# A change to a kernel

A Trainium2 kernel in Tile for eight cores. Each change is traced through the code before it is run; then its result is given, and at the end why.

## The inputs

From the reference program:

~~~python
D_MODEL = 1024
BATCH = 1
SEQ = 1024
DEPTH = 1
HEAD_DIM = 64
N_Q_HEADS = 8
N_KV_HEADS = 2
Q_PER_KV = N_Q_HEADS // N_KV_HEADS
ATTN_WIDTH = N_Q_HEADS * HEAD_DIM
KV_WIDTH = N_KV_HEADS * HEAD_DIM
WINDOW = 128
BLOCK = 128
N_BUCKETS = 32
MAX_DISTANCE = 128
SSM_HEAD_DIM = 64
SSM_HEADS = 8
SSM_GROUPS = 2
HEADS_PER_GROUP = SSM_HEADS // SSM_GROUPS
SSM_WIDTH = SSM_HEADS * SSM_HEAD_DIM
D_STATE = 128
CONV_K = 4
CHUNK = 128
XBC_WIDTH = SSM_WIDTH + 2 * SSM_GROUPS * D_STATE
MIX_WIDTH = ATTN_WIDTH + SSM_WIDTH
IN_WIDTH = ATTN_WIDTH + 2 * KV_WIDTH + SSM_WIDTH + XBC_WIDTH + SSM_HEADS
D_FF = -(-8 * D_MODEL // (3 * 256)) * 256
EPS = 1e-6
kernel_name = "hymba_swa_sink_ssd_adaln_block"
_first_inputs = setup_float32
_narrow_inputs = setup_float32
~~~

The reference program's inputs, by name, type and shape, before any split over the cores:

~~~text
x: bfloat16 [1, 1024, 1024]
c: bfloat16 [1, 1024]
ada_w: bfloat16 [1, 1024, 6144]
ada_b: bfloat16 [1, 6144]
norm1: bfloat16 [1, 1024]
w_in: bfloat16 [1, 1024, 2312]
conv_w: bfloat16 [1, 4, 1024]
conv_b: bfloat16 [1, 1024]
dt_bias: bfloat16 [1, 8]
A_log: bfloat16 [1, 8]
D_skip: bfloat16 [1, 8]
sinks: bfloat16 [1, 8]
attn_out_norm: bfloat16 [1, 512]
ssm_out_norm: bfloat16 [1, 512]
w_o: bfloat16 [1, 1024, 1024]
norm2: bfloat16 [1, 1024]
w_gate_up: bfloat16 [1, 1024, 5632]
w_down: bfloat16 [1, 2816, 1024]
rel_bias: bfloat16 [32, 8]
final_norm: bfloat16 [1024]
~~~

## The kernel

This version passes the check below. Parts that the changes do not touch are left out, as marked.

~~~python
from contextlib import ExitStack
import ml_dtypes
import numpy as np
from concourse import bass, mybir
from concourse.libnrt import (
    TRN2_NUM_CORES_PER_NODE as NODE,
    PhysicalAddress,
    get_dma_mask_from_physical,
    logical_to_physical_core_id,
)
I32 = mybir.dt.int32
BF, F16, F32 = mybir.dt.bfloat16, mybir.dt.float16, mybir.dt.float32
F = mybir.ActivationFunctionType
A = mybir.AluOpType
AX = mybir.AxisListType.X
# ... lines 16 to 35 left out
def _consts():
    bf = ml_dtypes.bfloat16
    mats = np.zeros((128, 4 * 128 + 384), np.float32)
# ... lines 39 to 49 left out
    flags = np.zeros((8, 128, 16), np.float32)
# ... lines 51 to 59 left out
        flags[r] = row
# ... lines 61 to 63 left out
def _arms(tc, engines):
    for arm in tc.SwitchCoreId(engines, n=4 * NODE):
# ... lines 66 to 69 left out
        def route(rank, base=base, n4=n4, me=me):
            to = _phys(base + rank, n4)
            pa = PhysicalAddress.from_phys(to)
            return dict(pid=pa.pnc, routing_id=pa.rid, dma_engine_mask=get_dma_mask_from_physical(me, to))
# ... lines 74 to 76 left out
def kernel(tc, ins, outs):
    nc = tc.nc
    V, S, G, T = nc.vector, nc.scalar, nc.gpsimd, nc.tensor
    mats_np, flags_np = _consts()
    mats_d = nc.inline_tensor(mats_np, name="mats_const")
    flags_d = nc.inline_tensor(flags_np, name="flags_const")
    out = outs[0]
    ins = {k: v[:] for k, v in ins.items()}
    EXPLN, TANH, SILU = "natural_log_exp_and_others", "exp_and_others", "silu_and_others"
    ET = mybir.EngineType
    es = ExitStack()
    with es:
        cp = es.enter_context(tc.sbuf_pool(name="cp", bufs=1))
        wk = es.enter_context(tc.sbuf_pool(name="wk", bufs=2))
        pp = es.enter_context(tc.psum_pool(name="pp", bufs=8))
        dp = es.enter_context(tc.tile_pool(name="dp", bufs=1, space=bass.MemoryType.DRAM))
        def ps(shape, dt=F32, name="ps"):
            return pp.tile(shape, dt, name=name, tag="b")
        def ct(shape, dt, name, tag=None):
            return cp.tile(shape, dt, name=name, tag=tag or name)
        def after(a, *bs):
            for b in bs:
                tc.add_manual_dep(
                    a.ins,
                    b.ins.name,
# ... lines 102 to 105 left out
        ag2 = ct([128, 8, 32], F32, "ag2")
        agA = ct([128, 2, 8], F32, "agA")
        agD = ct([128, 8, 4], F32, "agD")
        agT = ct([128, 8, 256], BF, "agT")
        rx = ct([128, 2, 1024], BF, "rx")
        rx2 = ct([128, 2, 1024], BF, "rx2")
        gath = ct([128, 2, 4, 1024], BF, "gath")
        cc = es.enter_context(
# ... lines 114 to 120 stand in the diff
        sems = list(cc.sems)
        sem = sems.pop
        S.preload_act_table_set(EXPLN)
        ada = ct([128, 6144], BF, "ada")
        queue = [nc.sync.dma_start(out=ada[:, 0:2048], in_=ins["ada_w"][0, :, 0:2048])]
        def ld(dst, src, depth=2, gate=None):
            d = nc.sync.dma_start(out=dst, in_=src)
            if len(queue) >= depth:
                after(d, queue[-depth])
            if gate is not None:
                after(d, gate)
            queue.append(d)
        pid = nc.sync.partition_id()
        par = pid % 2
        p0 = pid // 2
        gpar = nc.gpsimd.partition_id() % 2
        vpar = nc.vector.partition_id() % 2
# ... lines 138 to 144 stand in the diff
        nc.scalar.dma_start(out=prA[48:56, :], in_=row(ins["norm1"], 8))
        nc.scalar.dma_start(out=prA[56:64, :], in_=row(ins["norm2"], 8))
        relb = ct([33, 4], BF, "relb")
# ... lines 148 to 159 stand in the diff
        cwx = ins["conv_w"][0, :, bass.ds(gpar * 256, 256)].rearrange("k (u f) -> k u f", u=2)
        G.dma_start(out=prB[0:8, :], in_=cwx)
        cwb = ins["conv_w"][0].rearrange("k (s f) -> k s f", f=256)[:, 2:4, bass.ds(gpar * 128, 128)]
        G.dma_start(out=prB[8:16, :], in_=cwb)
        G.dma_start(out=prB[16:18, :], in_=row(ins["attn_out_norm"], 2))
        G.dma_start(out=prB[18:20, :], in_=row(ins["ssm_out_norm"], 2))
        ident = mats[:, 0:128]
        triu = mats[:, 128:256]
        anti = mats[:, 256:384]
        slow = mats[:, 384:512]
        onehot = mats[0:33, 512:896]
        ones1 = ct([1, 256], BF, "ones1")
        V.memset(ones1[:], 1.0)
        onesf = ct([128, 128], F32, "onesf")
        V.memset(onesf[:], 1.0)
        kz = ct([128, 2, 384], F16, "kz")
# ... lines 176 to 178 left out
        def rstd(dst, ms):
            n = ms.shape[-1]
            l = wk.tile([128, 4], F32, name="lnr")
            S.activation(l[:, 0:n], ms, F.Ln, bias=eps[:])
            S.activation(dst, l[:, 0:n], F.Exp, scale=-0.5)
# ... lines 184 to 194 left out
        cond = ct([128, 1], F16, "cond")
# ... lines 196 to 198 left out
        V.tensor_tensor(cond[:], ce[:], c_in[:], A.mult)
        id16 = ct([128, 128], F16, "id16")
        triuf = ct([128, 128], F32, "triuf")
        V.tensor_copy(id16[:], ident)
        pm = ps([128, 16], name="pm")
        for j in range(16):
            T.matmul(pm[:, j : j + 1], ada[:, j * 128 : j * 128 + 128], cond[:], start=True, stop=True)
        m1 = ct([128, 16], F32, "m1")
        m1_ready = V.tensor_copy(m1[:], pm[:])
        V.tensor_copy(triuf[:], triu)
        s_ = sem()
        n1 = cc.remote_dma_broadcast_einops(ag1[:], m1[:], remote_sem=s_, repeat="R p f -> S p R f")
        cc.wait_inc(s_, n1, acquire=[ag1[:]])
        win = ins["w_in"][0].rearrange("(k p) c -> p k c", p=128)
        wx = ct([128, 8, 512], BF, "wx")
# ... lines 214 to 230 stand in the diff
        ld(wo[:, 2:4, :], wov[bass.ds(par * 256 + 512, 256), :].rearrange("(t p) d -> p t d", p=128))
        wgu_in = ins["w_gate_up"][0].rearrange("(k p) c -> p k c", p=128)
        wg = ct([128, 8, 1408], BF, "wg")
        wu = ct([128, 8, 1408], BF, "wu")
        chunks = [(o, 256) for o in range(0, 1280, 256)] + [(1280, 128)]
        for o, n in chunks:
            ld(wg[:, :, o : o + n], wgu_in[:, :, bass.ds(par * 1408 + o, n)])
            ld(wu[:, :, o : o + n], wgu_in[:, :, bass.ds(par * 1408 + 2816 + o, n)])
        wd = ct([128, 11, 1024], BF, "wd")
        wdv = ins["w_down"][0].rearrange("(t p) d -> p t d", p=128)
        for o, n in ((0, 2), (2, 2), (4, 2), (6, 2), (8, 2), (10, 1)):
            ld(wd[:, o : o + n, :], wdv[:, o : o + n, :])
        fnb = ct([128, 1024], BF, "fnb")
        fn_ap = ins["final_norm"]
        ld(fnb[:], bass.AP(tensor=fn_ap.tensor, offset=fn_ap.offset, ap=[[0, 128], [1, 1024]]))
# ... lines 246 to 251 left out
        pc = ct([128, 64], F32, "pc")
# ... lines 253 to 255 left out
        pcb = ct([128, 20], F32, "pcb")
# ... lines 257 to 259 left out
        G.dma_start(out=fdr[:], in_=fb[:])
        hrow = ct([1, 16], BF, "hrow")
        for n, nm in enumerate(("dt_bias", "A_log", "D_skip", "sinks")):
            G.dma_start(out=hrow[:, 4 * n : 4 * n + 4], in_=ins[nm])
        cbr = ct([1, 512], BF, "cbr")
        G.dma_start(out=cbr[:, 0:256], in_=ins["conv_b"][:, bass.ds(gpar * 256, 256)])
        cbv = ins["conv_b"].rearrange("o (s f) -> o s f", f=256)
        G.dma_start(
            out=cbr[:, 256:512].rearrange("o (s f) -> o s f", s=2), in_=cbv[:, 2:4, bass.ds(gpar * 128, 128)]
        )
        bias = ct([128, 4, 256], BF, "bias")
        fd = fdr[:]
        win_ap = bass.AP(tensor=fd.tensor, offset=fd.offset, ap=[[1, 128], [384, 4], [1, 256]])
        G.dma_start(out=bias[:], in_=win_ap)
        sq = ct([128, 1024], BF, "sq")
        ss = ct([128, 3], F32, "ss")
# ... lines 276 to 286 stand in the diff
            V.tensor_scalar(dgx[:, t, :], ident, rs[:, t : t + 1], None, A.mult)
        mod = ct([128, 48], F32, "mod")
        a1 = ct([128, 8], F32, "a1")
        hT = ct([128, 8, 384], F16, "hT")
        pxt = []
        for k in range(8):
            p_ = ps([128, 384], name="pxt")
            for t in (1, 2, 0):
                o = t * 128
                T.matmul(p_[:, o : o + 128], xt[:, t, k * 128 : k * 128 + 128], dgx[:, t, :], start=True, stop=True)
            pxt.append(p_)
        V.tensor_reduce(mod[:, 0:16], ag1[:].rearrange("p r j -> p j r"), AX, A.add)
        V.tensor_tensor(mod[:, 0:16], mod[:, 0:16], pc[:, 0:16], A.add)
        V.scalar_tensor_tensor(a1[:], mod[:, 8:16], 1.0, pc[:, 48:56], A.add, A.mult)
        for k in range(8):
            if k % 2 == 0:
# ... lines 303 to 314 stand in the diff
                V.tensor_copy(xbT[:, u, 0:259], px[u][:])
            G.tensor_scalar(xbT[:, u, 0:3], xbT[:, u, 0:3], flags[:, 1:2], None, A.mult)
        pdt = ps([128, 8], name="pdt")
        for j in range(2):
            for k in range(8):
                T.matmul(
                    pdt[:, 4 * j : 4 * j + 4],
                    hT[:, k, 128 + j * 128 : 256 + j * 128],
                    wz[:, k, 256:260],
# ... lines 324 to 326 left out
        phb = ps([128, 16], name="phb")
        T.matmul(phb[:], ones1[:, 0:128], hrow[:], start=True, stop=True)
# ... lines 329 to 332 left out
        S.activation(ea[:], alg, F.Exp)
        def b2(ap):
            return ap.unsqueeze(1).to_broadcast([128, 2, 4])
# ... lines 336 to 338 left out
        V.tensor_tensor(jr(dtr[:]), jr(pdt[:]), b2(dtb), A.add)
        ax = ct([128, 8], F32, "ax")
        V.scalar_tensor_tensor(ax[:], dtr[:], -1.0, dtr[:], A.mult, A.max)
        S.activation(ax[:], ax[:], F.Exp, scale=-1.0)
        S.activation(ax[:], ax[:], F.Ln, bias=1.0)
        S.preload_act_table_set(TANH)
        V.tensor_scalar(cbr[:], cbr[:], 0.5, None, A.mult)
        dt_ = ct([128, 8], F32, "dt_")
# ... lines 347 to 356 stand in the diff
        acs = ct([128, 16], F32, "acs")
        V.tensor_copy(acs[:], pa[:])
# ... lines 359 to 375 stand in the diff
        nD = cc.remote_dma_broadcast_einops(agD[:], Dp[:], remote_sem=s_, repeat="R p f -> S p R f")
        cc.wait_inc(s_, nD, acquire=[agD[:]])
        dtd = ct([128, 12], F32, "dtd")
# ... lines 379 to 404 stand in the diff
        ssA = ct([128, 2], F32, "ssA")
        at = [{}, {}]
        def scores(j):
            a = at[j]
            a["mx"] = wk.tile([128, 4], F32, name="mx")
            a["esk"] = wk.tile([128, 4], F32, name="esk")
            a["rsum"] = wk.tile([128, 4], F32, name="rsum")
            a["s"] = []
            for u in range(2):
                p_ = ps([128, 2, 256], name="pscore")
                a["s"].append(p_)
                for e in range(2):
                    h = 2 * u + e
                    T.matmul(
                        p_[:, e, :],
                        qT[:, u, j * 128 : j * 128 + 128],
                        kz[:, e, j * 128 : j * 128 + 256],
                        start=True,
                        stop=False,
                    )
                    if j == 0:
                        T.matmul(p_[:, e, 0:128], anti, bias0[:, h, :], start=False, stop=False)
                        T.matmul(p_[:, e, 128:256], anti, bias[:, h, 128:256], start=False, stop=True)
                    else:
                        T.matmul(p_[:, e, :], anti, bias[:, h, :], start=False, stop=True)
        def rowmax(j):
            a = at[j]
            for u in range(2):
                V.tensor_reduce(a["mx"][:, 2 * u : 2 * u + 2], a["s"][u][:], AX, A.max)
            V.tensor_tensor(a["mx"][:], a["mx"][:], snk, A.max)
            V.tensor_tensor(a["esk"][:], snk, a["mx"][:], A.subtract)
            V.tensor_scalar(a["mx"][:], a["mx"][:], -1.0, None, A.mult)
        def probs(j):
            a = at[j]
            a["P"] = wk.tile([128, 4, 256], F16, name="Pm", tag="a")
            for h in range(4):
                S.activation(
                    a["P"][:, h, :],
                    a["s"][h // 2][:, h % 2, :],
                    F.Exp,
                    bias=a["mx"][:, h : h + 1],
                    accum_out=a["rsum"][:, h : h + 1],
                )
            S.activation(a["esk"][:], a["esk"][:], F.Exp)
        def ptrans(j):
            a = at[j]
            ppt = ps([128, 8, 128], F16, "ppt")
            for h in range(4):
                for s_ in range(2):
                    T.transpose(ppt[:, 2 * h + s_, :], a["P"][:, h, s_ * 128 : s_ * 128 + 128], id16[:])
            a["PT"] = wk.tile([128, 8, 128], F16, name="PT", tag="b")
            V.tensor_copy(a["PT"][:, 0:4, :], ppt[:, 0:4, :])
            S.activation(a["PT"][:, 4:8, :], ppt[:, 4:8, :], F.Copy)
            V.tensor_tensor(a["rsum"][:], a["rsum"][:], a["esk"][:], A.add)
            V.reciprocal(a["rsum"][:], a["rsum"][:])
        def pvalue(j):
            a = at[j]
            po = ps([128, 4, 64], name="po")
            for h in range(4):
                for s_ in range(2):
                    T.matmul(po[:, h, :], a["PT"][:, 2 * h + s_, :], vt[:, j + s_, :], start=s_ == 0, stop=s_ == 1)
            V.tensor_tensor(hv(ya[:, j, :]), po[:], b64(a["rsum"][:]), A.mult)
            sj = wk.tile([128, 256], BF, name="sj")
            S.activation(sj[:], ya[:, j, :], F.Square, scale=512 ** -0.5, accum_out=ssA[:, j : j + 1])
# ... lines 469 to 479 stand in the diff
        S.activation(Br, ptB[:], F.Copy)
        ptx = ps([128, 2, 256], BF, "ptx")
        for u in range(2):
            for j in range(2):
                T.transpose(ptx[:, j, u * 128 : u * 128 + 128], xcT[:, u, j * 128 : j * 128 + 128], ident)
# ... lines 485 to 490 stand in the diff
        Tm = ct([128, 256], BF, "Tm")
        V.tensor_copy(Tm[:], pT[:])
# ... lines 493 to 516 stand in the diff
        yd = ct([128, 2, 256], F32, "yd")
        dI = ct([128, 4, 128], BF, "dI")
        def ssd_mats(j):
# ... lines 520 to 526 stand in the diff
            T.matmul(pcb_[:], xcT[:, 2, cs], xcT[:, 3, cs], start=True, stop=True)
            cbm = wk.tile([128, 128], BF, name="cbm")
            V.tensor_tensor(cbm[:], pcb_[:], triu, A.mult)
            V.tensor_tensor(W[:, j], L[:], cbm[:].unsqueeze(1).to_broadcast([128, 4, 128]), A.mult)
        def ssd_y(j):
            py = ps([128, 256], name="py")
            for r in range(4):
                o = slice(r * 64, r * 64 + 64)
# ... lines 535 to 549 stand in the diff
        fl4 = lambda c_: flags[:, c_ : c_ + 3].unsqueeze(2).to_broadcast([128, 3, 4])
        V.tensor_tensor(De[:], agDq[:, 0:3, bass.ds(vpar, 1), :].rearrange("p q g f -> p q (g f)"), fl4(2), A.mult)
        V.tensor_tensor(De[:], De[:], fl4(5), A.add)
        V.tensor_copy(wts[:, 0], fl4(2))
        V.tensor_tensor(wts[:, 0, 1, :], wts[:, 0, 1, :], De[:, 2, :], A.mult)
        V.tensor_tensor(De[:, 1, :], De[:, 1, :], De[:, 2, :], A.mult)
        V.tensor_tensor(wts[:, 0, 0, :], wts[:, 0, 0, :], De[:, 1, :], A.mult)
        V.tensor_tensor(wts[:, 1], wts[:, 0], cd[:, 0, :].unsqueeze(1).to_broadcast([128, 3, 4]), A.mult)
        yT = ct([128, 2, 4, 128], BF, "yT")
        agTq = agT[:].rearrange("p (q g) f -> p q g f", g=2)
        def carry(j):
# ... lines 561 to 580 stand in the diff
                T.matmul(pyo[:], xcT[:, 3, cs], S0[:], start=True, stop=False)
            for q in range(3):
                T.matmul(pyo[:], xcT[:, 3, cs], mst[:, j, q, :], start=(q == 0 and j == 0), stop=q == 2)
            yg = wk.tile([128, 256], F32, name="yg", tag="c")
# ... lines 585 to 644 stand in the diff
                p_ = ps([128, 512], name="pw")
# ... lines 646 to 675 stand in the diff
            dg = wk.tile([128, 128], F16, name="dg")
# ... lines 677 to 695 stand in the diff
            n = min(2, 11 - i0)
            pgu = ps([128, 2, 2, 128], name="pgu")
            for i in range(n):
                for w_, wt in ((0, wg), (1, wu)):
                    for k in range(8):
                        T.matmul(
                            pgu[:, w_, i, :],
                            wt[:, k, (i0 + i) * 128 : (i0 + i) * 128 + 128],
                            h2T[:, k, rows],
                            start=k == 0,
                            stop=k == 7,
                        )
            sg = wk.tile([128, 2, 128], F32, name="sg", tag="c")
# ... lines 709 to 732 stand in the diff
            ss_ = [sem() for _ in groups]
            for r, route, incoming in _arms(tc, [ET.Pool, ET.SP]):
                p_, g_ = r // 2, r % 2
                mine = next(i for i, q in enumerate(groups) if p_ in q)
                dst = gath[:, j, p_, g_ * 512 : g_ * 512 + 512]
                cc.remote_dma(dst, yo[:, j, g_, :], remote_sem=ss_[mine], **route(0))
                if r == 0:
                    for s_, q in zip(ss_, groups):
                        lo, hi = q[0], q[-1] + 1
# ... lines 742 to 763 stand in the diff
        ffn_up(0, 4)
        ffn_up(0, 6)
        ffn_in2(1)
        for i0 in (8, 10):
            ffn_up(0, i0)
# ... lines 769 to 783 stand in the diff
~~~

## The check

Each version is built for the chip and then run in the instruction-level simulator with its race detector on. The run must end, and the outputs must be finite and agree with the reference within bounds. A version can fail by a data race, a semaphore race, a deadlock, NaN or inf, wrong values, a read of memory that it has not written, or a refusal by the build. The simulator fills memory that was never written with NaN and refuses most reads of bytes that still belong to an earlier tile. Tile gives a tile its slot at its first write; tiles of one tag take their slots in the order in which the code first writes them, while other ready work may be reordered; a deadlock over slots is found when the kernel is built.

## Change 1, to the kernel above

~~~diff
--- before.py
+++ after.py
@@ -114,7 +114,7 @@
             tc.collective(
                 replica_groups=[list(range(8))],
                 shared_outs=[ag1[:], ag2[:], agA[:], agD[:], agT[:], rx[:], rx2[:], gath[:]],
-                sems=18,
+                sems=24,
             )
         )
         es.enter_context(tc.manual_schedule(engines={ET.PE, ET.Activation, ET.DVE, ET.Pool}))
@@ -138,7 +138,6 @@
         c_in = ct([128, 1], BF, "c_in")
         nc.scalar.dma_start(out=c_in[:], in_=ins["c"].rearrange("o (p f) -> p (o f)", f=1))
         mats = ct([128, 896], BF, "mats")
-        nc.scalar.dma_start(out=mats[:], in_=mats_d[:, :])
         row = lambda ap, n: ap.rearrange("o (r f) -> (o r) f", r=n)
         prA = ct([64, 128], BF, "prA")
         nc.scalar.dma_start(out=prA[0:48, :], in_=row(ins["ada_b"], 48))
@@ -148,12 +147,10 @@
         V.memset(relb[:], 1.0)
         nc.scalar.dma_start(out=relb[0:32, :], in_=ins["rel_bias"])
         xt = ct([128, 3, 1024], BF, "xt")
-        ld(
-            xt[:, 1:3, :],
-            ins["x"][0, bass.ds(p0 * 256, 256), :].rearrange("(t p) d -> p t d", p=128),
-            4,
-        )
-        ld(xt[:, 0, :], ins["x"][0, bass.ds((p0 * 256 + 896) % 1024, 128), :], 4)
+        ld(xt[:, 1, :], ins["x"][0, bass.ds(p0 * 256, 128), :], 8)
+        ld(xt[:, 2, :], ins["x"][0, bass.ds(p0 * 256 + 128, 128), :], 8)
+        ld(mats[:], mats_d[:, :], 8)
+        ld(xt[:, 0, :], ins["x"][0, bass.ds((p0 * 256 + 896) % 1024, 128), :], 8)
         flags = ct([128, 16], F32, "flags")
         nc.sync.dma_start(out=flags[:], in_=flags_d[bass.ds(pid, 1), :, :].rearrange("o p f -> (o p) f"))
         prB = ct([20, 128], BF, "prB")
@@ -214,17 +211,17 @@
         wq = ct([128, 8, 384], BF, "wq")
         wv = ct([128, 8, 64], BF, "wv")
         wz = ct([128, 8, 260], BF, "wz")
-        ld(wx[:, :, 0:256], win[:, :, bass.ds(par * 256 + 1280, 256)], 4)
-        ld(wx[:, :, 256:384], win[:, :, bass.ds(par * 128 + 1792, 128)], 4, gate=m1_ready)
+        ld(wx[:, :, 0:256], win[:, :, bass.ds(par * 256 + 1280, 256)], 4, gate=m1_ready)
+        ld(wx[:, :, 256:384], win[:, :, bass.ds(par * 128 + 1792, 128)], 4)
         ld(wx[:, :, 384:512], win[:, :, bass.ds(par * 128 + 2048, 128)], 3)
         ld(wz[:, :, 256:260], win[:, :, bass.ds(par * 4 + 2304, 4)], 4)
         ld(wq[:, :, 256:320], win[:, :, bass.ds(par * 64 + 512, 64)], 4)
         ld(wq[:, :, 320:384], win[:, :, bass.ds(par * 64 + 512, 64)], 4)
         ld(wq[:, :, 0:256], win[:, :, bass.ds(par * 256, 256)], 4)
+        ld(ada[:, 2048:4096], ins["ada_w"][0, :, 2048:4096], 3)
+        ld(ada[:, 4096:6144], ins["ada_w"][0, :, 4096:6144], 3)
         ld(wv[:], win[:, :, bass.ds(par * 64 + 640, 64)], 4)
         ld(wz[:, :, 0:256], win[:, :, bass.ds(par * 256 + 768, 256)], 3)
-        ld(ada[:, 2048:4096], ins["ada_w"][0, :, 2048:4096], 3)
-        ld(ada[:, 4096:6144], ins["ada_w"][0, :, 4096:6144], 3)
         wo = ct([128, 4, 1024], BF, "wo")
         wov = ins["w_o"][0]
         ld(wo[:, 0:2, :], wov[bass.ds(par * 256, 256), :].rearrange("(t p) d -> p t d", p=128))
@@ -276,11 +273,6 @@
         rs = ct([128, 3], F32, "rs")
         for t in (1, 2, 0):
             S.activation(sq[:], xt[:, t, :], F.Square, scale=1.0 / 32, accum_out=ss[:, t : t + 1])
-        diag = ct([128, 16, 128], BF, "diag")
-        for k in range(4):
-            for u in range(4):
-                c_ = 2 * k + u if u < 2 else 6 + 2 * k + u
-                V.tensor_scalar(diag[:, 4 * k + u, :], ident, pcb[:, c_ : c_ + 1], 0.5, A.mult, A.mult)
         dgx = ct([128, 3, 128], F16, "dgx")
         rstd(rs[:], ss[:])
         for t in (1, 2, 0):
@@ -303,12 +295,16 @@
                 V.tensor_scalar(hT[:, k, :], pxt[k][:], a1[:, k : k + 1], mod[:, k : k + 1], A.mult, A.add)
             else:
                 S.activation(hT[:, k, :], pxt[k][:], F.Identity, bias=mod[:, k : k + 1], scale=a1[:, k : k + 1])
+        diag = ct([128, 16, 128], BF, "diag")
+        for k in range(4):
+            for u in range(4):
+                c_ = 2 * k + u if u < 2 else 6 + 2 * k + u
+                V.tensor_scalar(diag[:, 4 * k + u, :], ident, pcb[:, c_ : c_ + 1], 0.5, A.mult, A.mult)
         xbT = ct([128, 4, 264], F16, "xbT")
         px = [ps([128, 259], name="px") for _ in range(4)]
-        for k in range(8):
-            for u in range(4):
-                T.matmul(px[u][:], wx[:, k, u * 128 : u * 128 + 128], hT[:, k, 125:384], start=k == 0, stop=k == 7)
-        for u in (2, 0, 1, 3):
+        for k, u in [(k, u) for us in ((0, 1), (2,), (3,)) for k in range(8) for u in us]:
+            T.matmul(px[u][:], wx[:, k, u * 128 : u * 128 + 128], hT[:, k, 125:384], start=k == 0, stop=k == 7)
+        for u in range(4):
             if u % 2:
                 S.activation(xbT[:, u, 0:259], px[u][:], F.Copy)
             else:
@@ -347,10 +343,29 @@
         V.scalar_tensor_tensor(dt_[:], dtr[:], 0.0, ax[:], A.max, A.add)
         dtA = ct([128, 8], F32, "dtA")
         V.scalar_tensor_tensor(jr(dtA[:]), jr(dt_[:]), -1.0, b2(ea[:]), A.mult, A.mult)
+        def b64(ap, n=4):
+            return ap.unsqueeze(2).to_broadcast([128, n, 64])
+        def hv(ap):
+            return ap.rearrange("p (r d) -> p r d", d=64)
+        xcT = ct([128, 4, 256], BF, "xcT")
+        def conv(u):
+            pcv = ps([128, 256], name="pcv")
+            T.matmul(pcv[:], cbr[:, u * 128 : u * 128 + 128], ones1[:], start=True, stop=False)
+            for k in (3, 2, 1, 0):
+                T.matmul(pcv[:], diag[:, 4 * k + u, :], xbT[:, u, k : k + 256], start=False, stop=k == 0)
+            th = wk.tile([128, 256], F32, name="th", tag="c")
+            S.activation(th[:], pcv[:], F.Tanh)
+            V.scalar_tensor_tensor(xcT[:, u, :], th[:], 1.0, pcv[:], A.add, A.mult)
         pk = ps([128, 384], name="pk")
         for k in range(8):
             T.matmul(pk[:], wq[:, k, 256:384], hT[:, k, :], start=k == 0, stop=k == 7)
         S.activation(kz[0:64, 0, :], pk[0:64, :], F.Copy)
+        V.tensor_copy(kz[64:128, 1, :], pk[64:128, :])
+        lts_t = ct([128, 2, 4, 128], F32, "lts")
+        for j in range(2):
+            for r in range(4):
+                G.tensor_scalar(lts_t[:, j, r, :], slow, dtA[:, 4 * j + r : 4 * j + r + 1], None, A.mult)
+        conv(0)
         pa = ps([128, 16], name="pa")
         T.matmul(pa[:, 0:8], triuf[:], dtA[:], start=True, stop=True)
         T.matmul(pa[:, 8:16], onesf[:], dtA[:], start=True, stop=True)
@@ -359,17 +374,11 @@
         dec = ct([128, 12], F32, "dec")
         V.tensor_tensor(dec[:, 4:12], acs[:, 8:16], acs[:, 0:8], A.subtract)
         V.tensor_tensor(dec[:, 0:4], dec[:, 4:8], acs[:, 12:16], A.add)
-        V.tensor_copy(kz[64:128, 1, :], pk[64:128, :])
+        conv(1)
         S.activation(dec[:], dec[:], F.Exp)
         ecd = ct([128, 16], F32, "ecd")
         S.activation(ecd[:], acs[:], F.Exp)
         cd = jr(ecd[:, 8:16])
-        qT = ct([128, 2, 256], F16, "qT")
-        for u in range(2):
-            pq = ps([128, 256], name="pq")
-            for k in range(8):
-                T.matmul(pq[:], wq[:, k, u * 128 : u * 128 + 128], hT[:, k, 128:384], start=k == 0, stop=k == 7)
-            S.activation(qT[:, u, :], pq[:], F.Copy, scale=0.125)
         Dp = ct([128, 4], F32, "Dp")
         V.tensor_tensor(Dp[:], cd[:, 0, :], cd[:, 1, :], A.mult)
         s_ = sem()
@@ -379,26 +388,16 @@
         V.tensor_tensor(dtd[:, 0:4], dec[:, 0:4], dt_[:, 0:4], A.mult)
         V.tensor_tensor(dtd[:, 4:8], dec[:, 8:12], dt_[:, 4:8], A.mult)
         V.tensor_tensor(dtd[:, 8:12], dec[:, 4:8], dt_[:, 0:4], A.mult)
-        lts = []
-        lts_t = ct([128, 2, 4, 128], F32, "lts")
-        for j in range(2):
-            lt = lts_t[:, j]
-            lts.append(lt)
-            for r in range(4):
-                G.tensor_scalar(lt[:, r, :], slow, dtA[:, 4 * j + r : 4 * j + r + 1], None, A.mult)
-        xcT = ct([128, 4, 256], BF, "xcT")
-        for u in (2, 0, 1, 3):
-            pcv = ps([128, 256], name="pcv")
-            T.matmul(pcv[:], cbr[:, u * 128 : u * 128 + 128], ones1[:], start=True, stop=False)
-            for k in (3, 2, 1, 0):
-                T.matmul(pcv[:], diag[:, 4 * k + u, :], xbT[:, u, k : k + 256], start=False, stop=k == 0)
-            th = wk.tile([128, 256], F32, name="th", tag="c")
-            S.activation(th[:], pcv[:], F.Tanh)
-            V.scalar_tensor_tensor(xcT[:, u, :], th[:], 1.0, pcv[:], A.add, A.mult)
-        def b64(ap, n=4):
-            return ap.unsqueeze(2).to_broadcast([128, n, 64])
-        def hv(ap):
-            return ap.rearrange("p (r d) -> p r d", d=64)
+        conv(2)
+        conv(3)
+        qT = ct([128, 2, 256], F16, "qT")
+        def qproj(u):
+            pq = ps([128, 256], name="pq")
+            for k in range(8):
+                T.matmul(pq[:], wq[:, k, u * 128 : u * 128 + 128], hT[:, k, 128:384], start=k == 0, stop=k == 7)
+            S.activation(qT[:, u, :], pq[:], F.Copy, scale=0.125)
+        qproj(0)
+        qproj(1)
         bias0 = ct([128, 4, 128], BF, "bias0")
         V.tensor_scalar(bias0[:], bias[:, :, 0:128], flags[:, 0:1], None, A.add)
         ya = ct([128, 2, 256], F16, "ya")
@@ -469,11 +468,50 @@
             s_ = sem()
             n_ = cc.remote_dma_broadcast_einops(agA[:, j, :], ssA[:, j : j + 1], remote_sem=s_, repeat="R p f -> S p (R f)")
             cc.wait_inc(s_, n_, acquire=[agA[:, j, :]])
+        def mod2_send():
+            pm2 = ps([128, 32], name="pm2")
+            for j in range(32):
+                T.matmul(pm2[:, j : j + 1], ada[:, 2048 + j * 128 : 2176 + j * 128], cond[:], start=True, stop=True)
+            m2 = ct([128, 32], F32, "m2")
+            V.tensor_copy(m2[:], pm2[:])
+            s_ = sem()
+            n2 = cc.remote_dma_broadcast_einops(ag2[:], m2[:], remote_sem=s_, repeat="R p f -> S p R f")
+            cc.wait_inc(s_, n2, acquire=[ag2[:]])
+        g16 = ct([128, 32], F16, "g16")
+        def mod2_recv():
+            V.tensor_reduce(mod[:, 16:48], ag2[:].rearrange("p r j -> p j r"), AX, A.add)
+            V.tensor_tensor(mod[:, 16:48], mod[:, 16:48], pc[:, 16:48], A.add)
+            V.tensor_copy(g16[:, 0:8], mod[:, 16:24])
+            V.tensor_copy(g16[:, 8:16], mod[:, 40:48])
+            V.scalar_tensor_tensor(g16[:, 16:24], mod[:, 32:40], 1.0, pc[:, 56:64], A.add, A.mult)
+            V.tensor_copy(g16[:, 24:32], mod[:, 24:32])
+        def spread(n, dst, m=128):
+            for hf in range(2):
+                pg = ps([128, 512], name="pg")
+                for j in range(4):
+                    c_ = n * 8 + hf * 4 + j
+                    T.matmul(
+                        pg[0:m, j * 128 : j * 128 + 128],
+                        g16[:, c_ : c_ + 1].to_broadcast([128, m]) if m > 1 else g16[:, c_ : c_ + 1],
+                        id16[:],
+                        start=True,
+                        stop=True,
+                    )
+                S.activation(dst[:, hf * 512 : hf * 512 + 512], pg[0:m, :], F.Copy)
         mid2 = ct([128, 7, 256], BF, "mid2")
         xdt, xdec, Br = mid2[:, 0:2], mid2[:, 2:5], mid2[:, 5].rearrange("p (j f) -> p j f", j=2)
         xr = ct([128, 2, 256], BF, "xr")
         flat2 = lambda ap: ap.rearrange("p j f -> p (j f)")
-        scores(0)
+        zs = ct([128, 2, 256], F32, "zs")
+        Ez = ct([128, 2, 256], F32, "Ez")
+        def zproj(j):
+            pz = ps([128, 256], name="pz")
+            for k in range(8):
+                T.matmul(pz[:], hT[:, k, 128 + j * 128 : 256 + j * 128], wz[:, k, 0:256], start=k == 0, stop=k == 7)
+            th = wk.tile([128, 256], F32, name="th", tag="c")
+            S.activation(th[:], pz[:], F.Tanh, scale=0.5)
+            V.scalar_tensor_tensor(zs[:, j, :], th[:], 1.0, pz[:], A.add, A.mult)
+            G.tensor_tensor(hv(Ez[:, j, :]), hv(zs[:, j, :]), b64(ecd[:, 4 * j : 4 * j + 4]), A.mult)
         ptB = ps([128, 2, 128], BF, "ptB")
         for j in range(2):
             T.transpose(ptB[:, j, :], xcT[:, 2, j * 128 : j * 128 + 128], ident)
@@ -485,6 +523,7 @@
         ptxf = ptx[:].rearrange("p j f -> p (j f)")
         V.tensor_tensor(hv(flat2(xdec[:, 0:2, :])), hv(ptxf), b64(dtd[:, 0:8], 8), A.mult)
         S.activation(xr[:], ptx[:], F.Copy)
+        scores(0)
         pT = ps([128, 256], name="pT")
         for j in range(2):
             T.matmul(pT[:], Br[:, j, :], xdec[:, j, :], start=j == 0, stop=j == 1)
@@ -493,24 +532,23 @@
         s_ = sem()
         nT = cc.remote_dma_broadcast_einops(agT[:], Tm[:], remote_sem=s_, repeat="R p f -> S p R f")
         cc.wait_inc(s_, nT, acquire=[agT[:]])
-        rowmax(0)
-        probs(0)
         vt = ct([128, 3, 64], F16, "vt")
         pv = ps([128, 3, 64], name="pv")
         for t in range(3):
             for k in range(8):
                 T.matmul(pv[:, t, :], hT[:, k, t * 128 : t * 128 + 128], wv[:, k, :], start=k == 0, stop=k == 7)
+        rowmax(0)
         S.activation(vt[:], pv[:], F.Copy)
-        zs = ct([128, 2, 256], F32, "zs")
-        Ez = ct([128, 2, 256], F32, "Ez")
-        def zproj(j):
-            pz = ps([128, 256], name="pz")
-            for k in range(8):
-                T.matmul(pz[:], hT[:, k, 128 + j * 128 : 256 + j * 128], wz[:, k, 0:256], start=k == 0, stop=k == 7)
-            th = wk.tile([128, 256], F32, name="th", tag="c")
-            S.activation(th[:], pz[:], F.Tanh, scale=0.5)
-            V.scalar_tensor_tensor(zs[:, j, :], th[:], 1.0, pz[:], A.add, A.mult)
-            G.tensor_tensor(hv(Ez[:, j, :]), hv(zs[:, j, :]), b64(ecd[:, 4 * j : 4 * j + 4]), A.mult)
+        probs(0)
+        mod2_send()
+        late = ct([128, 6, 1024], BF, "late", "ada")
+        td, yo = late[:, 0:2], late[:, 2:4].rearrange("p j (h f) -> p j h f", h=2)
+        gb = ct([128, 2, 1024], F16, "gb", "diag")
+        a2b = late[:, 4].bitcast(F16)
+        shr = late[0:1, 5].bitcast(F16)
+        zproj(0)
+        ptrans(0)
+        V.tensor_tensor(hv(flat2(xdt)), hv(flat2(xr[:])), b64(dt_[:], 8), A.mult)
         mid = ct([128, 3, 1024], BF, "mid", "wx")
         W = mid[:, 0].rearrange("p (j r f) -> p j r f", j=2, r=4)
         mst = mid[:, 1:3].rearrange("p j f -> p (j f)")[:, 0:1536].rearrange("p (j q f) -> p j q f", j=2, q=3)
@@ -520,7 +558,7 @@
             cs = slice(j * 128, j * 128 + 128)
             pb = ps([128, 4, 128], name="pb")
             for r in range(4):
-                T.matmul(pb[:, r, :], lts[j][:, r, :], triuf[:], start=True, stop=True)
+                T.matmul(pb[:, r, :], lts_t[:, j, r, :], triuf[:], start=True, stop=True)
             L = wk.tile([128, 4, 128], BF, name="L", tag="b")
             S.activation(L[:], pb[:], F.Exp)
             pcb_ = ps([128, 128], name="pcb")
@@ -535,15 +573,15 @@
                 T.matmul(py[:, o], W[:, j, r, :], xdt[:, j, o], start=True, stop=False)
                 T.matmul(py[:, o], dI[:, r, :], xr[:, j, o], start=False, stop=True)
             V.tensor_tensor(yd[:, j, :], py[:], zs[:, j, :], A.mult)
-        zproj(0)
-        ptrans(0)
-        V.tensor_tensor(hv(flat2(xdt)), hv(flat2(xr[:])), b64(dt_[:], 8), A.mult)
+        pvalue(0)
         ssd_mats(0)
         for r in range(4):
             V.tensor_scalar(dI[:, r, :], ident, dsk[:, r : r + 1], None, A.mult)
-        pvalue(0)
         zproj(1)
         ssd_y(0)
+        S.preload_act_table_set(EXPLN)
+        mod2_recv()
+        spread(0, gb[:, 0])
         wts = ct([128, 2, 3, 4], F32, "wts")
         De = ct([128, 3, 4], F32, "De")
         agDq = agD[:].rearrange("p (q g) f -> p q g f", g=2)
@@ -561,20 +599,7 @@
             m_ = mst[:, j].rearrange("p q (r d) -> p q r d", d=64)
             src = agTq[:, 0:3, bass.ds(vpar, 1), :].rearrange("p q g (r d) -> p q (g r) d", d=64)
             V.tensor_tensor(m_, src, wts[:, j].unsqueeze(3).to_broadcast([128, 3, 4, 64]), A.mult)
-        def attn_out(j):
-            r8 = wk.tile([128, 8], F32, name="r8")
-            V.tensor_tensor(r8[:], agA[:, j, :], flags[:, 8:16], A.mult)
-            r1 = wk.tile([128, 1], F32, name="r1")
-            V.tensor_reduce(r1[:], r8[:], AX, A.add)
-            rstd(r1[:], r1[:])
-            dg = wk.tile([128, 128], F16, name="dg")
-            V.tensor_scalar(dg[:], id16[:], r1[:], None, A.mult)
-            pt = ps([128, 2, 128], name="pty")
-            for u in range(2):
-                T.matmul(pt[:, u, :], ya[:, j, u * 128 : u * 128 + 128], dg[:], start=True, stop=True)
-            for u in range(2):
-                S.activation(yT[:, j, u, :], pt[:, u, :], F.Copy, scale=pcb[:, 16 + u : 17 + u])
-        def ssm_out(j):
+        def mixer_out(j):
             cs = slice(j * 128, j * 128 + 128)
             pyo = ps([128, 256], name="pyo")
             if j:
@@ -585,60 +610,27 @@
             V.tensor_tensor(yg[:], pyo[:], Ez[:, j, :], A.mult)
             V.tensor_tensor(yg[:], yg[:], yd[:, j, :], A.add)
             sj = wk.tile([128, 256], BF, name="sj")
-            r1 = wk.tile([128, 1], F32, name="r1s")
-            S.activation(sj[:], yg[:], F.Square, scale=1.0 / 32, accum_out=r1[:])
-            rstd(r1[:], r1[:])
+            rr = wk.tile([128, 2], F32, name="rr")
+            S.activation(sj[:], yg[:], F.Square, scale=1.0 / 32, accum_out=rr[:, 0:1])
+            r8 = wk.tile([128, 8], F32, name="r8")
+            V.tensor_tensor(r8[:], agA[:, j, :], flags[:, 8:16], A.mult)
+            V.tensor_reduce(rr[:, 1:2], r8[:], AX, A.add)
+            rstd(rr[:], rr[:])
             yn = wk.tile([128, 256], F16, name="yns")
-            V.tensor_scalar(yn[:], yg[:], r1[:], None, A.mult)
+            V.tensor_scalar(yn[:], yg[:], rr[:, 0:1], None, A.mult)
+            dg = wk.tile([128, 128], F16, name="dg")
+            V.tensor_scalar(dg[:], id16[:], rr[:, 1:2], None, A.mult)
             pt = ps([128, 2, 128], F16, "pty")
             for u in range(2):
                 T.transpose(pt[:, u, :], yn[:, u * 128 : u * 128 + 128], id16[:])
+            pt2 = ps([128, 2, 128], name="pty")
+            for u in range(2):
+                T.matmul(pt2[:, u, :], ya[:, j, u * 128 : u * 128 + 128], dg[:], start=True, stop=True)
             for u in range(2):
                 V.tensor_scalar(yT[:, j, 2 + u, :], pt[:, u, :], pcb[:, 18 + u : 19 + u], None, A.mult)
-        pm2 = ps([128, 32], name="pm2")
-        for j in range(32):
-            T.matmul(pm2[:, j : j + 1], ada[:, 2048 + j * 128 : 2176 + j * 128], cond[:], start=True, stop=True)
-        m2 = ct([128, 32], F32, "m2")
-        V.tensor_copy(m2[:], pm2[:])
-        s_ = sem()
-        n2 = cc.remote_dma_broadcast_einops(ag2[:], m2[:], remote_sem=s_, repeat="R p f -> S p R f")
-        cc.wait_inc(s_, n2, acquire=[ag2[:]])
-        scores(1)
-        ssd_mats(1)
-        carry(0)
-        rowmax(1)
-        probs(1)
-        S.preload_act_table_set(EXPLN)
-        ssm_out(0)
-        attn_out(0)
-        V.tensor_tensor(hv(xdec[:, 2, :]), hv(xr[:, 0, :]), b64(dtd[:, 8:12]), A.mult)
-        pS = ps([128, 256], name="pS")
-        T.matmul(pS[:], Br[:, 0, :], xdec[:, 2, :], start=True, stop=True)
-        S0 = ct([128, 256], BF, "S0")
-        S.activation(S0[:], pS[:], F.Copy)
-        V.tensor_reduce(mod[:, 16:48], ag2[:].rearrange("p r j -> p j r"), AX, A.add)
-        V.tensor_tensor(mod[:, 16:48], mod[:, 16:48], pc[:, 16:48], A.add)
-        a2 = ct([128, 8], F32, "a2")
-        V.scalar_tensor_tensor(a2[:], mod[:, 32:40], 1.0, pc[:, 56:64], A.add, A.mult)
-        g16 = ct([128, 16], F16, "g16")
-        V.tensor_copy(g16[:, 0:8], mod[:, 16:24])
-        V.tensor_copy(g16[:, 8:16], mod[:, 40:48])
-        gb = ct([128, 2, 1024], F16, "gb", "diag")
-        def gates(n):
-            for hf in range(2):
-                pg = ps([128, 512], name="pg")
-                for j in range(4):
-                    c_ = n * 8 + hf * 4 + j
-                    T.matmul(
-                        pg[:, j * 128 : j * 128 + 128],
-                        g16[:, c_ : c_ + 1].to_broadcast([128, 128]),
-                        id16[:],
-                        start=True,
-                        stop=True,
-                    )
-                S.activation(gb[:, n, hf * 512 : hf * 512 + 512], pg[:], F.Copy)
-        gates(0)
-        tx = ct([128, 2, 1024], BF, "tx", "lts")
+            for u in range(2):
+                S.activation(yT[:, j, u, :], pt2[:, u, :], F.Copy, scale=pcb[:, 16 + u : 17 + u])
+        tx = ct([128, 2, 1024], BF, "tx", "wz")
         def w_out(j):
             for hf in range(2):
                 o = slice(hf * 512, hf * 512 + 512)
@@ -646,30 +638,35 @@
                 for f in (2, 3, 0, 1):
                     T.matmul(p_[:], yT[:, j, f, :], wo[:, f, o], start=f == 2, stop=f == 1)
                 V.tensor_tensor(tx[:, j, o], p_[:], gb[:, 0, o], A.mult)
-        def swap(dst, src):
-            s_ = sem()
+        def swap(dst, src, cuts):
+            ss_ = [sem() for _ in cuts]
             for r, route, incoming in _arms(tc, [ET.Pool]):
-                cc.remote_dma(dst, src, remote_sem=s_, **route(r ^ 1))
-            cc.wait_inc(s_, 16, acquire=[dst], expected_ns=2000)
+                to = route(r ^ 1)
+                for s_, (a, b) in zip(ss_, cuts):
+                    cc.remote_dma(dst[:, a:b], src[:, a:b], remote_sem=s_, **to)
+            for s_, (a, b) in zip(ss_, cuts):
+                cc.wait_inc(s_, 16, acquire=[dst[:, a:b]], expected_ns=2000)
         x1 = ct([128, 2, 1024], F16, "x1", "mid2")
-        late = ct([128, 2, 2, 1024], BF, "late", "ada")
-        td, yo = late[:, 0], late[:, 1].rearrange("p j (h f) -> p j h f", h=2)
         h2T = ct([128, 8, 256], F16, "h2T", "wq")
         pw = {}
         fin = [{}, {}]
-        def resid(j, d, a, b):
+        HALVES = [(0, 512), (512, 1024)]
+        CUTS = [(0, 512), (512, 768), (768, 1024)]
+        def resid(j, d, a, b, cuts=HALVES):
+            for n, (lo, hi) in enumerate(cuts):
+                p_ = ps([128, 512], name="pw")
+                d[j, n] = p_[:, 0 : hi - lo]
+                T.matmul(d[j, n], ident, a[:, lo:hi], start=True, stop=False)
+                T.matmul(d[j, n], ident, b[:, lo:hi], start=False, stop=False)
+        def ffn_in(j):
+            s2 = wk.tile([128, 2], F32, name="s2")
+            x1a = wk.tile([128, 1024], BF, name="x1a", tag="a")
+            fin[j]["x1a"] = x1a
             for hf in range(2):
                 o = slice(hf * 512, hf * 512 + 512)
-                d[j, hf] = ps([128, 512], name="pw")
-                T.matmul(d[j, hf][:], ident, a[:, o], start=True, stop=False)
-                T.matmul(d[j, hf][:], ident, b[:, o], start=False, stop=False)
-        def ffn_in(j):
-            s2 = wk.tile([128, 2], F32, name="s2")
-            for hf in range(2):
-                o = slice(hf * 512, hf * 512 + 512)
-                T.matmul(pw[j, hf][:], ident, rx[:, j, o], start=False, stop=True)
-                V.tensor_copy(x1[:, j, o], pw[j, hf][:])
-                S.activation(sq[:, o], pw[j, hf][:], F.Square, scale=1.0 / 32, accum_out=s2[:, hf : hf + 1])
+                T.matmul(pw[j, hf], ident, rx[:, j, o], start=False, stop=True)
+                S.activation(sq[:, o], pw[j, hf], F.Square, scale=1.0 / 32, accum_out=s2[:, hf : hf + 1])
+                V.tensor_tensor(x1a[:, o], pw[j, hf], a2b[:, o], A.mult)
             r1 = wk.tile([128, 1], F32, name="r1f")
             V.tensor_tensor(r1[:], s2[:, 0:1], s2[:, 1:2], A.add)
             (rstd_v if j else rstd)(r1[:], r1[:])
@@ -677,19 +674,21 @@
             V.tensor_scalar(dg[:], id16[:], r1[:], None, A.mult)
             fin[j]["dg"] = dg
         def ffn_in2(j):
-            dg = fin[j]["dg"]
+            dg, x1a = fin[j]["dg"], fin[j]["x1a"]
+            rows = slice(j * 128, j * 128 + 128)
             for hf in range(2):
                 pt = ps([128, 4, 128], name="pth")
                 for k_ in range(4):
-                    k = hf * 4 + k_
-                    T.matmul(pt[:, k_, :], x1[:, j, k * 128 : k * 128 + 128], dg[:], start=True, stop=True)
-                for k_ in range(4):
-                    k = hf * 4 + k_
-                    o = h2T[:, k, j * 128 : j * 128 + 128]
-                    if k % 2 == 0:
-                        V.tensor_scalar(o, pt[:, k_, :], a2[:, k : k + 1], mod[:, 24 + k : 25 + k], A.mult, A.add)
-                    else:
-                        S.activation(o, pt[:, k_, :], F.Identity, bias=mod[:, 24 + k : 25 + k], scale=a2[:, k : k + 1])
+                    c_ = slice((hf * 4 + k_) * 128, (hf * 4 + k_) * 128 + 128)
+                    T.matmul(pt[:, k_, :], shr[:, c_], ones1[:, 0:128], start=True, stop=False)
+                    T.matmul(pt[:, k_, :], x1a[:, c_], dg[:], start=False, stop=True)
+                if hf:
+                    V.tensor_copy(h2T[:, 4:8, rows], pt[:])
+                else:
+                    S.activation(h2T[:, 0:4, rows], pt[:], F.Copy)
+            for hf in range(2):
+                o = slice(hf * 512, hf * 512 + 512)
+                S.activation(x1[:, j, o], pw[j, hf], F.Copy)
         actT = ct([128, 11, 256], BF, "actT", "hT")
         def ffn_up(j, i0):
             rows = slice(j * 128, j * 128 + 128)
@@ -709,24 +708,28 @@
             S.activation(sg[:, 0:n, :], pgu[:, 0, 0:n, :], F.Silu)
             V.tensor_tensor(actT[:, i0 : i0 + n, rows], sg[:, 0:n, :], pgu[:, 1, 0:n, :], A.mult)
         pd = {}
-        def ffn_down(j, hf):
-            o = slice(hf * 512, hf * 512 + 512)
+        def ffn_down(j, a, b):
             p_ = ps([128, 512], name="pd")
             for f in range(11):
-                T.matmul(p_[:], actT[:, f, j * 128 : j * 128 + 128], wd[:, f, o], start=f == 0, stop=f == 10)
-            V.tensor_tensor(td[:, j, o], p_[:], gb[:, 1, o], A.mult)
-        def final(j):
-            s2 = wk.tile([128, 2], F32, name="s2")
-            for hf in range(2):
-                o = slice(hf * 512, hf * 512 + 512)
-                T.matmul(pd[j, hf][:], ident, rx2[:, j, o], start=False, stop=True)
-                S.activation(sq[:, o], pd[j, hf][:], F.Square, scale=1.0 / 32, accum_out=s2[:, hf : hf + 1])
+                T.matmul(p_[:, 0 : b - a], actT[:, f, j * 128 : j * 128 + 128], wd[:, f, a:b], start=f == 0, stop=f == 10)
+            V.tensor_tensor(td[:, j, a:b], p_[:, 0 : b - a], gb[:, 1, a:b], A.mult)
+        def final_sum(j, cuts):
+            s2 = wk.tile([128, 4], F32, name="s2")
+            V.memset(s2[:], 0.0)
+            fin[j]["s2"] = s2
+            for n, (a, b) in enumerate(cuts):
+                dst = pd[j, n]
+                T.matmul(dst, ident, rx2[:, j, a:b], start=False, stop=True)
+                S.activation(sq[:, a:b], dst, F.Square, scale=1.0 / 32, accum_out=s2[:, n : n + 1])
+        def final(j, cuts):
+            s2 = fin[j]["s2"]
             r1 = wk.tile([128, 1], F32, name="r1f")
-            V.tensor_tensor(r1[:], s2[:, 0:1], s2[:, 1:2], A.add)
+            V.tensor_reduce(r1[:], s2[:], AX, A.add)
             rstd(r1[:], r1[:])
             yb = wk.tile([128, 512], BF, name="yb", tag="b")
-            S.activation(yb[:], pd[j, 1][:], F.Copy, scale=r1[:])
-            V.scalar_tensor_tensor(yo[:, j, 0, :], pd[j, 0][:], r1[:], fnb[:, 0:512], A.mult, A.mult)
+            for n, (a, b) in enumerate(cuts[1:]):
+                S.activation(yb[:, a - 512 : b - 512], pd[j, n + 1], F.Copy, scale=r1[:])
+            V.scalar_tensor_tensor(yo[:, j, 0, :], pd[j, 0], r1[:], fnb[:, 0:512], A.mult, A.mult)
             V.tensor_tensor(yo[:, j, 1, :], yb[:], fnb[:, 512:1024], A.mult)
         ov = out[0].rearrange("(p t q) d -> t q p d", p=4, t=2, q=128)
         def gather(j, groups):
@@ -742,22 +745,34 @@
                         n_ = sum(incoming(2 * a + b) for a in q for b in range(2))
                         cc.wait_inc(s_, n_, acquire=[gath[:, j, lo:hi]])
                         nc.sync.dma_start(out=ov[j, :, lo:hi], in_=gath[:, j, lo:hi])
+        carry(0)
+        mixer_out(0)
+        scores(1)
+        rowmax(1)
         w_out(0)
-        swap(rx[:, 0], tx[:, 0])
+        swap(rx[:, 0], tx[:, 0], HALVES)
+        probs(1)
+        V.tensor_tensor(hv(xdec[:, 2, :]), hv(xr[:, 0, :]), b64(dtd[:, 8:12]), A.mult)
+        pS = ps([128, 256], name="pS")
+        T.matmul(pS[:], Br[:, 0, :], xdec[:, 2, :], start=True, stop=True)
+        S0 = ct([128, 256], BF, "S0")
+        S.activation(S0[:], pS[:], F.Copy)
+        ssd_mats(1)
+        carry(1)
         ptrans(1)
+        ssd_y(1)
         pvalue(1)
-        ssd_y(1)
-        carry(1)
-        ssm_out(1)
-        attn_out(1)
+        spread(2, a2b)
+        spread(3, shr, 1)
+        resid(0, pw, xt[:, 1, :], tx[:, 0])
+        ffn_in(0)
+        ffn_in2(0)
+        mixer_out(1)
         w_out(1)
-        resid(0, pw, xt[:, 1, :], tx[:, 0])
-        swap(rx[:, 1], tx[:, 1])
-        ffn_in(0)
+        swap(rx[:, 1], tx[:, 1], HALVES)
         S.preload_act_table_set(SILU)
-        ffn_in2(0)
         ffn_up(0, 0)
-        gates(1)
+        spread(1, gb[:, 1])
         ffn_up(0, 2)
         resid(1, pw, xt[:, 2, :], tx[:, 1])
         ffn_in(1)
@@ -769,15 +784,18 @@
         for i0 in range(0, 11, 2):
             ffn_up(1, i0)
         S.preload_act_table_set(EXPLN)
-        ffn_down(0, 0)
-        ffn_down(0, 1)
-        swap(rx2[:, 0], td[:, 0])
-        ffn_down(1, 0)
+        for a, b in HALVES:
+            ffn_down(0, a, b)
+        swap(rx2[:, 0], td[:, 0], HALVES)
+        ffn_down(1, 0, 512)
         resid(0, pd, x1[:, 0], td[:, 0])
-        final(0)
-        ffn_down(1, 1)
-        swap(rx2[:, 1], td[:, 1])
+        final_sum(0, HALVES)
+        final(0, HALVES)
+        for a, b in CUTS[1:]:
+            ffn_down(1, a, b)
         gather(0, [(0, 1, 2, 3)])
-        resid(1, pd, x1[:, 1], td[:, 1])
-        final(1)
+        swap(rx2[:, 1], td[:, 1], CUTS)
+        resid(1, pd, x1[:, 1], td[:, 1], CUTS)
+        final_sum(1, CUTS)
+        final(1, CUTS)
         gather(1, [(0,), (1,), (2,), (3,)])
~~~

### Trace

1. Hunks in order.
- `sems=18` becomes 24.
- The `mats` load moves from the scalar queue to `ld`; the `xt` loads go from two to three; depths become 8.
- `gate=m1_ready` moves to the first `wx` load; the later `ada` loads move ahead of `wv`.
- `diag` is built after `hT`; `px` matmuls run in u groups (0,1),(2),(3).
- `conv`, `hv`, `b64`, `lts_t`, `kz` and `qproj` move; `lts` loses its sharing with `tx`.
- `mod2_send`, `mod2_recv`, `spread` and `zproj` are defined early; `late` (tag "ada") grows to 6 rows; `gb` keeps tag "diag".
- `attn_out` and `ssm_out` merge into `mixer_out`, with `rr` of width 2; `tx` takes tag "wz".
- `swap` takes cuts, with one semaphore per cut; `resid`, `final_sum` and `final` take cuts.
- `ffn_in` makes `x1a` (tag "a"); `ffn_in2` adds the shift by a K=1 matmul and writes `x1` from `pw`.
- The tail order changes; `gather(0)` now precedes the last swap.

2. Semaphores. Pops: `ag1`, `agD`, `agT`, `ag2` and two for `agA` give 6. Swaps take 2+2+2+3 = 9. Gathers take 1+4 = 5. The total is 20 of 24. Could two DMAs fill one count? Each cut pops its own: `ss_ = [sem() for _ in cuts]`, and `cc.wait_inc(s_, 16, acquire=[dst[:, a:b]]...)` waits for the full 16 that the Trainium skill's DMA page requires. For CUTS, the ranges 0–512, 512–768 and 768–1024 tile the row exactly.

3. Loads. `queue` holds 1 entry before the `xt` loads, so depth 8 adds no edge through five entries. Does the gate close a cycle? `m1_ready` needs `pm`, hence `ada[:, 0:2048]` and `cond`, and on the vector queue it follows `V.tensor_copy(id16[:], ident)`, which needs `mats`. All printed sources of these are written before the gated load. The lines forming `cond` are partly left out, but that code is not in the diff. `mats` is filled under the same name before `ident` is first read.

4. Convolution. `conv(0)` reads `cbr` after its 0.5 scaling, `diag` (built just after `hT`), and `xbT[:, 0, ...]`, written in `for u in range(4)`. Does an engine cycle arise? PE order: `pk`, `conv(0)`, `pa`, `conv(1)`. Vector order: `kz`, the `conv(0)` product, `acs`, `dec`, the `conv(1)` product. Scalar order: `kz`, tanh 0, tanh 1, exp of `dec`. Each waits only on something earlier in the code. TANH was preloaded before, and it is `exp_and_others`, which covers Exp. In `px`, each u owns a bank, with start at k=0 and stop at k=7, so regrouping changes no sum.

5. Tags with one buffer, size and last reader.
- `late`: 6·1024·2 = 12288 bytes, and `ada` is 6144·2 = 12288. The last `ada` read is `pm2` in `mod2_send`; the first `late` write is `spread(2, a2b)`, later.
- `gb`: 4096 against `diag` 4096; `conv(3)` precedes `spread(0, gb[:, 0])`.
- `tx`: 4096 against `wz` 8·260·2 = 4160; `zproj(1)` precedes `w_out(0)`.
- `x1` on "mid2": the last reads are `ssd_y(1)` (`xdt`) and `pS` (`Br`, `xdec[:, 2]`); `x1` is now first written in `ffn_in2(0)`, after both.
- `h2T` on "wq" follows `qproj(1)`; `actT` on "hT" follows `zproj(1)`; `mid` on "wx" follows `px`.

No later tile must be written before its predecessor's last use.

6. Two-buffer tags. "a": Pm0, Pm1, x1a0, x1a1, each 2048 bytes; x1a0 takes Pm0's slot after `ptrans(0)`, x1a1 takes Pm1's after `ptrans(1)`. "b": PT0, L0, L1, PT1, then `yb`; L1 needs PT0 free, and `pvalue(0)` precedes `ssd_mats(1)`. `dg`: mixer 0, ffn 0, mixer 1, ffn 1; the fourth needs `ffn_in2(0)` done, and it is earlier. `s2`: the third tile reuses ffn 0's, read before.

7. PSUM slots: eight banks. The new long holders are `pw[0, 0..1]`, kept until the `x1` copy in `ffn_in2(0)`: 2 held, plus two `pth`, makes 4. From `resid(1, pw, ...)` to `ffn_in2(1)` 2 are held while `pgu` tiles cycle. `scores(1)` holds 2 across `w_out(0)`, which adds 2. `resid(1, pd, ..., CUTS)` holds 3. The eight-bank limit is not approached by held tiles.

8. Accumulation bits. In `ffn_in2` the four regions of `pt` share a bank: for k_=0, `start=True` then `start=False, stop=True`; only then k_=1 clears the bank's bits. The Trainium skill's PSUM page says `first_mm` clears bits and not data, so region 0 keeps its finished sum; the same holds at k_=3. Each `resid` cut has its own tile. `pw` is read twice before being freed, with no further start on it.

9. Values in `ffn_in2`. `g16` columns 16–23 hold a2 and 24–31 the shift, matching `spread(2)` and `spread(3)`, where c_ = 16..23 and 24..31. `spread(3, shr, 1)` yields `pg[0, f] = g16[f, c_]` on partition 0 alone and reads only `pg[0:m, :]`. The first matmul adds shr[c]·1 over K=1; the second gives (x1·a2)[row, c]·r[row]. The old form was x1·r·a2 + shift, the same quantity. `late[1:128, 5]` is never written, but `shr[:, c_]` reads only row 0. Could rounding of `x1a` to BF matter? The product is rounded again into F16 `h2T`, and neighbouring activations are BF; that is modest.

10. `mixer_out`. `rr[:, 0:1]` comes from the Square accumulator, `rr[:, 1:2]` from the `agA` reduction, and `rstd` handles n = 2 within `l` of width 4. EXPLN is preloaded after `zproj(1)`, the last Tanh, and before these Ln calls. SILU is loaded after `mixer_out(1)`; `ffn_in(1)` then uses `rstd_v`. `S0` is assigned before `mixer_out(1)` first needs it, and `agA[:, 1]` is sent in `pvalue(1)`, earlier.

11. Final. `V.memset(s2[:], 0.0)` covers column 3 with three cuts and columns 2–3 with two, so the four-wide reduce reads no unwritten byte. `yb` gets 0–256 and 256–512 for CUTS. Vector operands: `x1a` takes one PSUM input and the SBUF `a2b`; the scalar_tensor_tensor takes `pd[j, 0]` and `fnb`, so one PSUM input each.

12. Cross-core order. Could `gather(0)` before `swap(rx2[:, 1])` block? Core 0's wait needs every core's `yo[:, 0]`, which needs only `rx2[:, 0]`, sent earlier everywhere. The wait graph stays forward. Gpsimd additions (`lts_t`, `Ez`) touch SBUF only.

13. Weighing. No step leaves an open fault. The riskiest new access is the retagged `late` holding `a2b` and `shr` over `ada`; it is closed by `mod2_send()` preceding `spread(2, a2b)`. Remaining doubt lies in the left-out lines and in how the builder takes the two `bitcast` views. The forecast is that this version will pass.

Verdict before the run: it passes the check (chance of passing: 82 in 100).

### Result

The version passed the check.

## Why change 1 passed

A near version deadlocked:

~~~text
concourse.bass_interp.DeadlockException: Deadlock detected!
Tile tx_741 (needed by I-799, InstTensorTensor from kernel.py::640) is waiting for a slot of tag 'lts' of pool 'cp' (bufs=1); all of that tag's slots are held by lts_422.
If the tiles on a line above must be live at the same time, raise bufs= for their tag or give some of them another tag.
Core 0, ins I-805, InstTensorTensor from kernel.py::640 deadlocked waiting for instruction I-799, InstTensorTensor from kernel.py::640 to start in instruction I-805
Core 0, ins I-806, BassTileSwitchBlock from kernel.py::65 deadlocked waiting for instruction I-799, InstTensorTensor from kernel.py::640 to complete in instruction I-806
[cut]
~~~

From that version to this one (the hunks that bear on the fault; 10 others are left out):

~~~diff
--- before.py
+++ after.py
@@ -631,5 +631,5 @@
             for u in range(2):
                 S.activation(yT[:, j, u, :], pt2[:, u, :], F.Copy, scale=pcb[:, 16 + u : 17 + u])
-        tx = ct([128, 2, 1024], BF, "tx", "lts")
+        tx = ct([128, 2, 1024], BF, "tx", "wz")
         def w_out(j):
             for hf in range(2):
~~~

The easiest place to break was a tag with `bufs=1`: a later tile gets its slot only after the earlier tile's last reader. `w_out(0)` first writes `tx` after `scores(1)`, yet `ssd_mats(1)` comes later still and runs `T.matmul(pb[:, r, :], lts_t[:, j, r, :], triuf[:], ...)` with j = 1.

With `tx = ct([128, 2, 1024], BF, "tx", "lts")` the near version made `tx` wait for `lts_422`. The message says so: `tx_741` "is waiting for a slot of tag 'lts'", held by `lts_422`. The tensor_tensor in `w_out(0)` thus waited for a read standing later in the code, behind it in the order. The other two lines of the message only queue behind it: I-805 is the same line 640 for the second half of the row, and I-806 is the switch block that `swap` opens.

The passing line is `tx = ct([128, 2, 1024], BF, "tx", "wz")`. The last reader of `wz` is `zproj(1)`, which comes before `ssd_y(0)` and so before `w_out(0)`. The size fits: 4096 bytes against 8·260·2 = 4160.

The rule comes from the message, the stated slot behaviour of Tile and this kernel's `tc.manual_schedule`: where the engines' order is fixed, a one-slot tag's old tile must not have its last use held behind the new tile's first write. The 10 other differing hunks are not printed and are marked as not bearing on the fault. The deadlock was found at build, so that version was never run.

On a chip. No chip run of this version is shown, and a pass in the simulator leaves that open.

The trace in hindsight. The forecast was right. Step 5 decided it: it named `wz` for `tx`, compared 4096 with 4160 and placed `zproj(1)` before `w_out(0)`. It did not say that `lts_t` is still read in `ssd_mats(1)`, after `w_out(0)`, which is why leaving "lts" was necessary.

Step 6 holds: tag "a" is first written Pm0, Pm1, x1a0, x1a1. Some statements off the deciding path are false. Step 7 ends by saying that held tiles do not approach the eight-bank limit, but the eight `pxt` tiles, which the change leaves alone, are all written before the first `hT` write frees one, so they fill all eight banks. Step 8 says that `pw` is read twice; it is read three times, by the Square, by the `x1a` product and by the `x1` copy, and still no further start falls on it. Step 2 says that `cc.wait_inc` waits for the 16; the call only declares the count, and later accesses of `dst[:, a:b]` wait for it. Step 12 calls `lts_t` and `Ez` Gpsimd additions, but both ran there before the change. Step 13 calls `late` retagged, but it was on tag "ada" already and only grew. Step 10 rested on `rstd_v`, whose body is left out, and step 9's rounding remark was an estimate; the passing run settles both within the check. Step 13's doubt over the two `bitcast` views is settled too: the build accepted them.

To carry over. When a tile is moved to another tile's one-slot tag, or calls are reordered around such a pair, check that the old tile's last reader, inside every later call of its helper functions, stands before the new tile's first write.
